# A change to a kernel

A Trainium2 kernel in raw Bass. Each change is traced through the code before it is run; then its result is given, and at the end why.

## The inputs

From the reference program:

~~~python
D_MODEL = 1024
BATCH = 1
SEQ = 512
DEPTH = 1
D_MIX = D_MODEL
HEAD_SIZE = 64
RWKV_DIM = D_MIX // 2
RWKV_HEADS = RWKV_DIM // HEAD_SIZE
POOL_DIM = D_MIX - RWKV_DIM
POOL_WINDOWS = (2, 4, 8, 16)
POOL_GROUPS = len(POOL_WINDOWS)
POOL_GROUP_DIM = POOL_DIM // POOL_GROUPS
DECAY_LORA = max(32, int(round(1.8 * D_MODEL ** 0.5 / 32)) * 32)
AAA_LORA = max(32, int(round(1.8 * D_MODEL ** 0.5 / 32)) * 32)
GATE_LORA = max(32, int(round(0.6 * D_MODEL ** 0.8 / 32)) * 32)
N_DIR = 2
RWKV_IN = 3 * RWKV_DIM + N_DIR * DECAY_LORA + N_DIR * AAA_LORA + GATE_LORA
D_IN = RWKV_IN + POOL_DIM
RWKV_SPLITS = (RWKV_DIM, 2 * RWKV_DIM, 3 * RWKV_DIM,
               3 * RWKV_DIM + N_DIR * DECAY_LORA,
               3 * RWKV_DIM + N_DIR * DECAY_LORA + N_DIR * AAA_LORA)
GN_EPS = 64e-5
RMS_EPS = 1e-5
N_KEYS = 128
N_EXPERTS = N_KEYS * N_KEYS
PEER_HEADS = 8
PEER_TOPK = 16
PEER_QDIM = 256
PEER_KHALF = PEER_QDIM // 2
PEER_BLOCK = 128
DEPTH_2 = 2
CHUNK = 64
def setup_inputs(seed=0):
    out = dict(first_inputs(seed))
    for name, value in second_inputs(seed + 1).items():
        if name != "x":
            out[name + "_2"] = value
    return out
def setup_inputs(seed=0):
    import zlib
    import numpy as np
    out = dict(_drawn_inputs(seed))
    spreads = {}
    factors = {'mem_norm_2': 8.0,
     'gla_gate_b_2': 3.506,
     'gla_out_norm_2': 13.565,
     'mem_qk_norm_2': 8.0,
     'conv_b_2': 2.848}
    for name, (base, spread) in spreads.items():
        noise = np.random.default_rng([zlib.crc32(name.encode()), seed]).standard_normal(out[name].shape)
        drawn = base * np.exp(spread * noise) if base else spread * noise
        out[name] = __import__('jax').numpy.asarray(drawn.astype(out[name].dtype))
    for name, factor in factors.items():
        out[name] = (out[name] * factor).astype(out[name].dtype)
    return out
~~~

## The kernel

This version passes the check below. Parts that the changes do not touch are left out, as marked.

~~~python
from contextlib import ExitStack, contextmanager
import concourse.bass as bass
from concourse import mybir
F32 = mybir.dt.float32
U32 = mybir.dt.uint32
I32 = mybir.dt.int32
ALU = mybir.AluOpType
ACT = mybir.ActivationFunctionType
AX = mybir.AxisListType.X
P = 128
S = 512
ST = S // P
D = 1024
DT = D // P
# ... lines 15 to 29 left out
EPS = 1e-6
MEM = 256
# ... lines 32 to 35 left out
GK = 96
# ... lines 37 to 39 left out
FF = 2816
FT = FF // P
# ... lines 42 to 51 left out
COLUMN_AT = {}
# ... lines 53 to 57 left out
    def __init__(self):
        self.taken = []
    def semaphore(self, nc, name):
        self.taken.append(nc.alloc_semaphore(name=name))
        return self.taken[-1]
# ... lines 63 to 66 left out
def col(c, name, at=0, n=1, parts=P):
    first = COLUMN_AT[name] + at
    return c.cols[0:parts, first:first + n]
# ... lines 70 to 77 left out
            def _(sp):
                sp.dma_start(c.x[:, :, :], x_t).then_inc(loaded, 16)
                sp.dma_start(c.cols[:, :], columns).then_inc(loaded, 16)
                sp.wait_ge(loaded, 32)
# ... lines 82 to 101 left out
            def _(dve):
                nc.vector.memset(c.ones64[:, :], 0.0).then_inc(heads_zeroed, 1)
                dve.wait_ge(heads_zeroed, 1)
                nc.vector.memset(c.ones64[0:HEAD, 0:HEAD], 1.0)
                nc.vector.memset(c.ones64[HEAD:P, HEAD:P], 1.0)
# ... lines 107 to 115 left out
def norm(nc, c, name, src, dst, gain, eps, tiles=DT, n=S, refined=False, parts=None):
    with ExitStack() as ctx:
        sq = ctx.enter_context(nc.sbuf_tensor(f"{name}_sq", [P, tiles, n], F32))
        rms = ctx.enter_context(nc.sbuf_tensor(f"{name}_rms", [P, n], F32))
        inv = ctx.enter_context(nc.sbuf_tensor(f"{name}_inv", [P, n], F32))
        ps = ctx.enter_context(nc.psum_tensor(f"{name}_ps", [P, 512], F32))
        if refined:
            mean = ctx.enter_context(nc.sbuf_tensor(f"{name}_mean", [P, n], F32))
            step = ctx.enter_context(nc.sbuf_tensor(f"{name}_step", [P, n], F32))
            stepped = c.semaphore(nc, f"{name}_stepped")
        high_made = c.semaphore(nc, f"{name}_high_made")
        squared = c.semaphore(nc, f"{name}_squared")
        scaled = c.semaphore(nc, f"{name}_scaled")
        scaled_sq = c.semaphore(nc, f"{name}_pool_squared")
        summed = c.semaphore(nc, f"{name}_summed")
        rooted = c.semaphore(nc, f"{name}_rooted")
        with nc.Block() as block:
# ... lines 133 to 151 left out
            def _(dve):
                nc.vector.memset(c.eps[:, 0:1], eps).then_inc(scaled, 1)
                if refined:
                    dve.wait_ge(rooted, 1)
                    nc.vector.tensor_scalar(mean[:, :], ps[:, 0:n], 1.0 / (tiles * P), eps, ALU.mult, ALU.add).then_inc(stepped, 1)
                    dve.wait_ge(stepped, 1)
                dve.wait_ge(rooted, 2)
                if refined:
                    refine_root(nc, dve, stepped, 1, mean[:, :], inv[:, :], step[:, :])
                for k in range(tiles):
                    nc.vector.scalar_tensor_tensor(out=dst[:, k, :], in0=src[:, k, :], scalar=col(c, gain, k),
                                                   in1=inv[:, :], op0=ALU.mult, op1=ALU.mult).then_inc(scaled, 1)
                if parts:
                    for k in range(tiles):
                        dve.wait_ge(scaled, k + 2)
                        take_high(nc, parts[0][:, k, :], dst[:, k, :]).then_inc(high_made, 1)
            @block.tensor
            def _(pe):
                for k in range(tiles):
                    if k % 2 == 0:
                        pe.wait_ge(squared, k // 2 + 1)
                    else:
                        pe.wait_ge(scaled_sq, k // 2 + 1)
                    last = nc.tensor.matmul(ps[:, 0:n], c.ones[:, :], sq[:, k, :], start=(k == 0), stop=(k == tiles - 1))
                last.then_inc(summed, 1)
F32R = mybir.dt.float32r
def take_high(nc, high, of):
    return nc.vector.tensor_copy(high.bitcast(F32R), of)
def take_low(nc, low, of, high):
    return nc.gpsimd.tensor_tensor(low.bitcast(F32R), of, high, ALU.subtract)
def three_passes(nc, out, w_high, w_low, x_high, x_low, start, stop):
    nc.tensor.matmul(out, w_high.bitcast(F32R), x_high.bitcast(F32R), start=start, stop=False)
    nc.tensor.matmul(out, w_high.bitcast(F32R), x_low.bitcast(F32R), start=False, stop=False)
# ... lines 185 to 193 stand in the diff
        self.high, self.low = ring("high", self.SPLIT), ring("low", self.SPLIT)
        self.loaded = [c.semaphore(nc, f"{name}_loaded{r}") for r in range(self.RAW)]
        self.high_made = c.semaphore(nc, f"{name}_high_made")
        self.low_made = c.semaphore(nc, f"{name}_low_made")
        self.wait_met = c.semaphore(nc, f"{name}_pool_wait_met")
        self.used = c.semaphore(nc, f"{name}_used")
    def load(self, sp, i, b):
        piece = b % self.pieces
        tile = i * (self.turn // self.pieces) + b // self.pieces
        sp.wait_ge(self.low_made, i * self.turn + b + 1)
        source = self.w[bass.ds(tile, 1), :, piece * self.per_piece:(piece + 1) * self.per_piece, :].rearrange("a p k n -> (a p) k n")
        sp.dma_start(self.raw[:, b % self.RAW, :, :], source).then_inc(self.loaded[b % self.RAW], 16)
    def make_high(self, dve, i, b):
        dve.wait_ge(self.loaded[b % self.RAW], (i * (self.turn // self.RAW) + b // self.RAW) * 16 + 16)
        dve.wait_ge(self.used, i * self.turn + b + 1)
        take_high(self.nc, self.high[:, b % self.SPLIT, :, :], self.raw[:, b % self.RAW, :, :]).then_inc(self.high_made, 1)
    def begin_low(self, pool):
        pool.sem_inc(self.low_made, self.RAW)
    def make_low(self, pool, i, b):
        pool.wait_ge(self.high_made, i * self.turn + b + 1)
        pool.sem_inc(self.wait_met, 1)
        s, r = b % self.SPLIT, b % self.RAW
# ... lines 216 to 221 stand in the diff
        for k in range(self.per_piece):
            at = piece * self.per_piece + k
            r = slice(0, rows(at))
            if ready is not None:
                pe.wait_ge(ready, at + 1)
            mm = three_passes(self.nc, out, self.high[r, s, k, :], self.low[r, s, k, :], x_high[r, at, :], x_low[r, at, :],
                              start=(at == 0), stop=(at == self.pieces * self.per_piece - 1))
        mm.then_inc(self.used, 1)
    def ahead(self, make, engine, i, b, last):
        if b + self.SPLIT < self.turn:
            make(engine, i, b + self.SPLIT)
        elif not last:
# ... lines 234 to 239 stand in the diff
    with ExitStack() as ctx:
        weights = SplitWeights(nc, c, ctx, name, w, DT // pieces, pieces, slots * pieces, width=m)
        ps = [ctx.enter_context(nc.psum_tensor(f"{name}_ps{s}", [P, S], F32)) for s in range(slots)]
        kept = c.semaphore(nc, f"{name}_kept")
        with nc.Block() as block:
            @block.sync
            def _(sp):
                with sp.Fori(0, turns) as i:
                    for b in range(slots * pieces):
                        weights.load(sp, i, b)
            @block.gpsimd
            def _(pool):
                weights.begin_low(pool)
                with pool.Fori(0, turns) as i:
                    for b in range(slots * pieces):
                        weights.make_low(pool, i, b)
            @block.vector
            def _(dve):
                with dve.Fori(0, turns) as i:
                    for b in range(slots * pieces):
                        weights.make_high(dve, i, b)
# ... lines 261 to 276 left out
def project_tokens_split(nc, c, name, w, dst, parts, width):
    with ExitStack() as ctx:
        raw, high, low = (ctx.enter_context(nc.sbuf_tensor(f"{name}_{x}", [P, parts, DT, width], F32)) for x in ("raw", "high", "low"))
        ps = [ctx.enter_context(nc.psum_tensor(f"{name}_ps{s}", [P, 512], F32)) for s in range(ST)]
        loaded = [c.semaphore(nc, f"{name}_w_loaded{n}") for n in range(2 * parts)]
        high_made = c.semaphore(nc, f"{name}_high_made")
        low_made = c.semaphore(nc, f"{name}_low_made")
        product = c.semaphore(nc, f"{name}_product")
        kept = c.semaphore(nc, f"{name}_kept")
        half = DT // 2
        with nc.Block() as block:
            @block.sync
            def _(sp):
                for n in range(2 * parts):
                    ks = slice(n % 2 * half, (n % 2 + 1) * half)
                    sp.dma_start(raw[:, n // 2, ks, :], w[n // 2][:, ks, :]).then_inc(loaded[n], 16)
            @block.vector
            def _(dve):
                for n in range(parts * DT):
                    if n % half == 0:
                        dve.wait_ge(loaded[n // half], 16)
                    take_high(nc, high[:, n // DT, n % DT, :], raw[:, n // DT, n % DT, :]).then_inc(high_made, 1)
            @block.gpsimd
            def _(pool):
                for n in range(parts * DT):
                    p, k = n // DT, n % DT
                    pool.wait_ge(high_made, n + 1)
                    take_low(nc, low[:, p, k, :], raw[:, p, k, :], high[:, p, k, :]).then_inc(low_made, 1)
            @block.tensor
            def _(pe):
                for p in range(parts):
                    for k in range(DT):
                        pe.wait_ge(low_made, p * DT + k + 1)
                        for t in range(ST):
# ... lines 311 to 313 left out
                            mm = three_passes(nc, ps[t][:, 0:width], c.h_high[:, k, here], c.h_low[:, k, here], high[:, p, k, :], low[:, p, k, :],
                                              start=(k == 0), stop=(k == DT - 1))
                            if k == DT - 1:
                                mm.then_inc(product, 1)
            @block.scalar
            def _(act):
                for n in range(parts * ST):
# ... lines 321 to 327 stand in the diff
    with ExitStack() as ctx:
        weights = SplitWeights(nc, c, ctx, name, w, k_tiles // pieces, pieces, turn)
        ps = [ctx.enter_context(nc.psum_tensor(f"{name}_ps{s}", [P, S], F32)) for s in range(slots)]
        bank_free = c.semaphore(nc, f"{name}_bank_free")
        y_high = c.semaphore(nc, f"{name}_y_high_done")
        y_low = c.semaphore(nc, f"{name}_y_low_made")
        with nc.Block() as block:
            @block.sync
            def _(sp):
# ... lines 337 to 345 stand in the diff
                    for k in range(k_tiles):
# ... lines 347 to 378 stand in the diff
                    for b in range(turn):
                        s = b // pieces
                        if b % pieces == 0:
# ... lines 382 to 402 stand in the diff
        gated = c.semaphore(nc, f"{name}_gated")
        multiplied = c.semaphore(nc, f"{name}_multiplied")
        ff_split = c.semaphore(nc, f"{name}_ff_high_made")
        ff_met = c.semaphore(nc, f"{name}_ff_wait_met")
# ... lines 407 to 429 stand in the diff
                        if s % 2:
                            act.wait_ge(convolved, j + 1 + slots)
# ... lines 432 to 478 stand in the diff
    slots = 4
    steps = IN_TILES // slots
    with ExitStack() as ctx:
        weights = SplitWeights(nc, c, ctx, "in_w", w, DT, 1, slots)
        ps = [ctx.enter_context(nc.psum_tensor(f"in_ps{s}", [P, S], F32)) for s in range(slots)]
        scale_made = c.semaphore(nc, "in_scale_made")
        kept = c.semaphore(nc, "in_kept")
        shifted = c.semaphore(nc, "in_shifted")
        past_added = c.semaphore(nc, "in_past_added")
        with nc.Block() as block:
            @block.sync
            def _(sp):
                with sp.Fori(0, steps) as i:
                    for s in range(slots):
                        weights.load(sp, i, s)
            @block.gpsimd
            def _(pool):
                weights.begin_low(pool)
                with pool.Fori(0, steps) as i:
                    for s in range(slots):
                        weights.make_low(pool, i, s)
# ... lines 500 to 507 left out
            def _(act):
                act.wait_ge(scale_made, 2)
                with act.Fori(0, steps) as i:
                    for s in range(slots):
                        weights.wait_tile(act, i, s)
                        nc.scalar.activation(tile3(p_t, i * slots + s), ps[s][:, :], ACT.Copy,
                                             scale=keep[:, bass.ds(i * slots + s, 1)]).then_inc(kept, 1)
            @block.vector
            def _(dve):
# ... lines 517 to 522 left out
                def turn_steps(i, last):
# ... lines 524 to 540 left out
def mixer_gates(nc, c, p_t, kk, lw, a, kd, gate, bonus, w_up, a_up, g_up):
    with ExitStack() as ctx:
        wu = ctx.enter_context(nc.sbuf_tensor("gates_w_up", [P, RW], F32))
        au = ctx.enter_context(nc.sbuf_tensor("gates_a_up", [P, RW], F32))
        gu = ctx.enter_context(nc.sbuf_tensor("gates_g_up", [P, 2, RW], F32))
        sq = ctx.enter_context(nc.sbuf_tensor("gates_sq", [P, 2, S], F32))
        length = ctx.enter_context(nc.sbuf_tensor("gates_length", [P, RT, S], F32))
        low = ctx.enter_context(nc.sbuf_tensor("gates_low", [P, 3, S], F32))
        ksum = ctx.enter_context(nc.sbuf_tensor("gates_ksum", [P, 2, S], F32))
        inv = ctx.enter_context(nc.sbuf_tensor("gates_inv", [P, RT, S], F32))
        ps = ctx.enter_context(nc.psum_tensor("gates_ps", [P, 4, S], F32))
# ... lines 552 to 554 left out
        squared = c.semaphore(nc, "gates_squared")
        summed = c.semaphore(nc, "gates_summed")
        rooted = c.semaphore(nc, "gates_rooted")
        unit = c.semaphore(nc, "gates_unit")
# ... lines 559 to 562 left out
        drained = c.semaphore(nc, "gates_drained")
        lw_scaled = c.semaphore(nc, "gates_lw_scaled")
        pairs = c.semaphore(nc, "gates_pairs")
# ... lines 566 to 568 left out
            def _(sp):
                sp.dma_start(wu[:, :], w_up).then_inc(loaded, 16)
                sp.dma_start(au[:, :], a_up).then_inc(loaded, 16)
                sp.dma_start(gu[:, :, :], g_up).then_inc(loaded, 16)
                sp.wait_ge(loaded, 48)
# ... lines 574 to 676 left out
    width = S + 2 * pad
# ... lines 678 to 683 left out
        ps = ctx.enter_context(nc.psum_tensor("pool_ps", [P, 4, S], F32))
# ... lines 685 to 688 left out
        ready = c.semaphore(nc, "pool_ready")
# ... lines 690 to 692 left out
            def _(sp):
                sp.dma_start(w[:, :, :], pool_w).then_inc(loaded, 16)
                sp.dma_start(per[:, :, :], inv_count.partition_broadcast(P)).then_inc(loaded, 16)
                sp.wait_ge(loaded, 32)
# ... lines 697 to 728 left out
            def _(pe):
                pe.wait_ge(loaded, 32)
                for g in range(4):
                    pe.wait_ge(ready, g + 1)
                    nc.tensor.matmul(ps[:, g, :], w[:, g, :], pooled[:, g, :], start=True, stop=True).then_inc(product, 1)
# ... lines 734 to 736 left out
        sq = ctx.enter_context(nc.sbuf_tensor("gn_sq", [P, RT, S], F32))
        rms = ctx.enter_context(nc.sbuf_tensor("gn_rms", [P, RT, S], F32))
        log = ctx.enter_context(nc.sbuf_tensor("gn_log", [P, RT, S], F32))
        spread_eps = ctx.enter_context(nc.sbuf_tensor("gn_spread_eps", [P, RT, S], F32))
        stepped = c.semaphore(nc, "gn_stepped")
        mean = ctx.enter_context(nc.psum_tensor("gn_mean", [P, RT, S], F32))
        var = ctx.enter_context(nc.psum_tensor("gn_var", [P, RT, S], F32))
        summed = c.semaphore(nc, "gn_summed")
        centred = c.semaphore(nc, "gn_centred")
        squared = c.semaphore(nc, "gn_squared")
        spread = c.semaphore(nc, "gn_spread")
        rooted = c.semaphore(nc, "gn_rooted")
# ... lines 749 to 797 left out
    def __init__(self, sem, names, start=0):
        self.sem, self.names, self.next, self.start = sem, names, 0, start
    def begin(self, engine):
        engine.sem_inc(self.sem, self.start)
# ... lines 802 to 816 left out
        def sb(name, shape):
            return ctx.enter_context(nc.sbuf_tensor(f"scan_{name}", shape, F32))
        def two(name, shape):
            return [sb(f"{name}{d}", shape) for d in range(2)]
        def sem(name):
            return c.semaphore(nc, f"scan_{name}")
# ... lines 823 to 840 left out
        ps = [ctx.enter_context(nc.psum_tensor(f"scan_ps{n}", [P, 4, P], F32)) for n in range(8)]
# ... lines 842 to 863 left out
        pair = lambda x: x.rearrange("p c (a d) -> p c a d", a=2)
# ... lines 865 to 1160 left out
    slots = 4
    tiles = 2 * HEADS
    with ExitStack() as ctx:
        weights = SplitWeights(nc, c, ctx, "wq_w", wq, DT, 1, slots)
        keys = ctx.enter_context(nc.sbuf_tensor("wq_keys", [P, slots, KEYS], F32))
        q = ctx.enter_context(nc.sbuf_tensor("wq_q", [P, slots, S], F32))
        ps = [ctx.enter_context(nc.psum_tensor(f"wq_ps{s}", [P, S], F32)) for s in range(slots)]
# ... lines 1168 to 1182 left out
            def _(pool):
                weights.begin_low(pool)
                with pool.Fori(0, tiles // slots) as i:
                    for s in range(slots):
                        weights.make_low(pool, i, s)
            @block.vector
            def _(dve):
                with dve.Fori(0, tiles // slots) as i:
                    for s in range(slots):
                        weights.make_high(dve, i, s)
# ... lines 1193 to 1226 left out
        def sb(name, shape, dt=F32):
            return ctx.enter_context(nc.sbuf_tensor(f"topk_{name}", shape, dt))
        self.nc, self.scores, self.idx, self.gate = nc, scores, idx, gate
# ... lines 1230 to 1243 left out
        self.total = sb("total", [P, HEADS])
# ... lines 1245 to 1261 left out
        rows = found.shape[1]
# ... lines 1263 to 1293 left out
        shape = [P, HEADS, TOPK, TOPK]
        square = lambda x: x[:, :, :].rearrange("p h (a b) -> p h a b", a=TOPK)
# ... lines 1296 to 1332 left out
        def sb(name, shape):
            return ctx.enter_context(nc.sbuf_tensor(f"mem_{name}", shape, F32))
        mem = sb("x", [P, DT, MEM])
        sq = sb("sq", [P, DT, MEM])
        log = sb("log", [P, MEM])
        inv = sb("inv", [P, MEM])
        eps = sb("eps", [P, 1])
        scaled = [c.h[:, 4 * n:4 * n + 4, :].rearrange("p a (b m) -> p (a b) m", m=MEM) for n in range(2)]
# ... lines 1341 to 1378 left out
            def _(dve):
                topk.keep_ranks(dve)
                topk.numbers(dve, 0)
                topk.rows(dve)
                topk.gates(dve, 0)
# ... lines 1384 to 1453 left out
    ahead = SLOTS - 1
    assert rest + BODY == KEYS and groups * group == P and U_TILES == topk.PAUSES
    with ExitStack() as ctx:
        def sb(name, shape, dt=F32):
            return ctx.enter_context(nc.sbuf_tensor(f"eu_{name}", shape, dt))
        def sem(name):
            return c.semaphore(nc, f"eu_{name}")
        u_tiles = u.rearrange("(j p) d -> j p d", p=P)
        halves = c.h[:, :, :].rearrange("p (r a) n -> p r (a n)", r=4)
        raw = halves[:, 0:2, :]
        own_high, own_low = ([sb(f"{x}{s}", [P, DT, P]) for s in range(SLOTS - 1)] for x in ("high", "low"))
        high = [x[:, :, :] for x in own_high] + [c.h_high[:, :, 0:P]]
        low = [x[:, :, :] for x in own_low] + [c.h_low[:, :, 0:P]]
        rows = [topk.scores[:, 0, n * 8:(n + 1) * 8, :].rearrange("p a k -> p (a k)") for n in range(2)]
# ... lines 1468 to 1474 left out
        first = sb("first", [P, 2, group, KEYS])
        second = sb("second", [P, 2, group, KEYS])
        gates = sb("gates", [P, 2, KEYS, CHUNK])
        ps = [ctx.enter_context(nc.psum_tensor(f"eu_ps{n}", [P, 512], F32)) for n in range(2)]
# ... lines 1479 to 1483 left out
        high_made = sem("high_made")
        low_made = sem("low_made")
# ... lines 1486 to 1590 left out
                def make_high(i, b):
                    act.wait_ge(used, i * BODY + b + 1)
                    for n in range(2):
                        act.wait_ge(u_turned, i * (2 * BODY) + 2 * b + n + 1 + 4)
                        nc.scalar.activation(high[b % SLOTS][:, 4 * n:4 * n + 4, :].bitcast(F32R), ps_u[n][:, :, :], ACT.Copy).then_inc(high_made, 1)
# ... lines 1596 to 1694 left out
    ahead = SLOTS - 1
# ... lines 1696 to 1698 left out
        def sb(name, shape, dt=F32):
            return ctx.enter_context(nc.sbuf_tensor(f"ev_{name}", shape, dt))
        def sem(name):
            return c.semaphore(nc, f"ev_{name}")
        v_tiles = v.rearrange("(j p) (k n) -> j p k n", p=P, n=P)
        raw = c.h[:, :, :].rearrange("p (r a) (b n) -> p r (a b) n", r=4, n=P)
        high, low = (sb(x, [P, SLOTS, DT, P]) for x in ("high", "low"))
# ... lines 1706 to 1709 left out
        rows = sb("rows", [P, 4, D])
# ... lines 1711 to 1717 left out
        high_made = sem("high_made")
        low_made = sem("low_made")
# ... lines 1720 to 1732 left out
        added = sem("added")
# ... lines 1734 to 1861 left out
        sq = ctx.enter_context(nc.sbuf_tensor(f"{name}_sq", [P, 2, n], F32))
        log = ctx.enter_context(nc.sbuf_tensor(f"{name}_log", [P, 2, n], F32))
        inv = ctx.enter_context(nc.sbuf_tensor(f"{name}_inv", [P, 2, n], F32))
        gain = ctx.enter_context(nc.sbuf_tensor(f"{name}_gain", [P, tiles], F32))
        ps = [ctx.enter_context(nc.psum_tensor(f"{name}_ps{s}", [P, 512], F32)) for s in range(2)]
        squared = c.semaphore(nc, f"{name}_squared")
        summed = c.semaphore(nc, f"{name}_summed")
# ... lines 1869 to 1871 left out
        scaled = c.semaphore(nc, f"{name}_scaled")
# ... lines 1873 to 1920 left out
        pair = ctx.enter_context(nc.sbuf_tensor("bias_pair", [P, 2], F32))
        ps = [ctx.enter_context(nc.psum_tensor(f"bias_ps{s}", [P, 512], F32)) for s in range(3)]
# ... lines 1923 to 1927 left out
        multiplied = c.semaphore(nc, "bias_multiplied")
        summed = c.semaphore(nc, "bias_summed")
# ... lines 1930 to 1941 left out
            def _(pool):
                nc.gpsimd.memset(flip[:, :], 0.0).then_inc(flip_made, 1)
                pool.wait_ge(flip_made, 1)
                nc.gpsimd.affine_select(out=flip[:, :], in_=flip[:, :], compare_op=ALU.not_equal, fill=1.0,
                                        base=1 - P, pattern=[[1, P]], channel_multiplier=1).then_inc(flip_made, 1)
# ... lines 1947 to 1960 left out
            def _(act):
                nc.scalar.preload_act_table_set("natural_log_exp_and_others")
                act.wait_ge(summed, 1)
                nc.scalar.activation(pair[:, :], ps[2][:, 0:2], ACT.Exp).then_inc(raised, 1)
# ... lines 1965 to 1982 left out
        def sb(name, shape):
            return ctx.enter_context(nc.sbuf_tensor(f"da_{name}", shape, F32))
        def sem(name):
            return c.semaphore(nc, f"da_{name}")
        steps = 2 * ST
# ... lines 1988 to 1991 left out
        low = sb("low", [P, 2, 2])
# ... lines 1993 to 1996 left out
        sq = sb("sq", [P, S])
        inv = sb("inv", [P, S])
        gain = sb("gain", [P, 1])
        ps = [[ctx.enter_context(nc.psum_tensor(f"da_ps{a}{b}", [P, S], F32)) for b in range(2)] for a in range(2)]
# ... lines 2001 to 2139 left out
                def square(e):
                    dve_s.wait(act, h, f"out{e}")
                    act_s.ends(nc.scalar.activation(sq[:, :], out[:, :], ACT.Square), f"sq{e}")
# ... lines 2143 to 2173 left out
        def sb(name_, shape):
            return ctx.enter_context(nc.sbuf_tensor(f"{name}_{name_}", shape, F32))
        def sem(name_):
            return c.semaphore(nc, f"{name}_{name_}")
        vz = sb("vz", [P, MT, MEM_HEADS, P])
        w = sb("w", [P, 2, 2, MEM])
        low = sb("low", [P, 2, 2])
        sums = sb("sums", [P, 2, 2])
        w_t = sb("w_t", [P, 2, 4, P])
        ps = [ctx.enter_context(nc.psum_tensor(f"{name}_ps{a}", [P, 2, S], F32)) for a in range(2)]
# ... lines 2184 to 2194 left out
        summed = sem("summed")
        steps = [(t, s) for t in range(2) for s in range(ST)]
# ... lines 2197 to 2274 left out
        ps = ctx.enter_context(nc.psum_tensor("gg_ps", [P, GH, S], F32))
# ... lines 2276 to 2281 left out
            def _(sp):
                sp.dma_start(gw[:, :], gate_w).then_inc(loaded, 16)
                sp.wait_ge(loaded, 16)
            @block.tensor
            def _(pe):
                pe.wait_ge(loaded, 16)
                for h in range(GH):
                    mm = nc.tensor.matmul(ps[0:GK, h, :], gw[:, h * GK:(h + 1) * GK], gl[0:16, 0, :], start=True, stop=True)
                    mm.then_inc(product, 1)
# ... lines 2291 to 2314 left out
        def sb(name, shape, dt=F32):
            return ctx.enter_context(nc.sbuf_tensor(f"gla_{name}", shape, dt))
        def sem(name):
            return c.semaphore(nc, f"gla_{name}")
# ... lines 2319 to 2336 left out
        sq = sb("sq", [GK, 2, S])
        inv = sb("inv", [GK, S])
# ... lines 2339 to 2346 left out
        ready = sem("masks_ready")
# ... lines 2348 to 2471 left out
def build(nc, a, out):
    with ExitStack() as ctx:
        def sb(name, shape, dt=F32):
            return ctx.enter_context(nc.sbuf_tensor(name, shape, dt))
# ... lines 2476 to 2480 left out
        c.ones = sb("ones", [P, P])
# ... lines 2482 to 2486 left out
        c.eps = sb("eps", [P, 1])
# ... lines 2488 to 2493 left out
        mixed_onto_residual(nc, c, "out0", a["w_out"], DT)
        experts(nc, c, a)
        clear_semaphores(nc, c)
        norm(nc, c, "norm_f", c.x, c.x, "norm_f", RMS_EPS)
        for layer in range(2):
# ... lines 2499 to 2512 stand in the diff
            def _(sp):
                sp.dma_start(out, c.x[:, :, :]).then_inc(stored, 16)
                sp.wait_ge(stored, 16)
@contextmanager
def normed_parts(nc, c, name, eps=EPS, refined=False):
# ... lines 2518 to 2526 stand in the diff
            return ctx.enter_context(nc.sbuf_tensor(f"mix_{name}", shape, F32))
        p_t = sb("p", [P, IN_TILES, S])
        with nc.sbuf_tensor("in_keep", [P, IN_TILES], F32) as keep:
            with normed_parts(nc, c, "norm1", RMS_EPS, refined=True):
                mixer_in(nc, c, a["w_in"], p_t, keep)
        mixer_pool(nc, c, p_t, a["pool_w"], a["inv_count"])
        gate = sb("gate", [P, RT, S])
# ... lines 2534 to 2544 left out
        def _(dve):
            for m in range(RT):
                forward = p_t[:, T_POOL + m, :]
                nc.vector.tensor_tensor(forward, forward, c.y[:, m, :], ALU.add)
def experts(nc, c, a):
    act_d = nc.dram_tensor("expert_act", [KEYS, P, DENSE], F32).ap()
    g_d = nc.dram_tensor("expert_gates", [DENSE // CHUNK, P, KEYS, CHUNK], F32).ap()
    with ExitStack() as ctx:
        def sb(name, shape, dt=F32):
            return ctx.enter_context(nc.sbuf_tensor(f"expert_{name}", shape, dt))
        idx = sb("idx", [P, HEADS * TOPK], I32)
        gate = sb("gate", [P, ST, HEADS * TOPK])
        h_n = sb("h_n", [P, D])
        dots = sb("dots", [P, HEADS * TOPK])
        with nc.sbuf_tensor("scores", [P, ST, 2 * HEADS, KEYS], F32) as scores, normed_parts(nc, c, "norm2", RMS_EPS, refined=True):
# ... lines 2560 to 2565 left out
def attention_layer(nc, c, a, layer):
    with ExitStack() as ctx:
        def sb(name, shape):
            return ctx.enter_context(nc.sbuf_tensor(f"at{layer}_{name}", shape, F32))
        scale = float(HEAD) ** -0.5
# ... lines 2571 to 2582 left out
        else:
# ... lines 2584 to 2592 left out
            low = sb("gate_low", [P, 1, S])
# ... lines 2594 to 2598 left out
def column_tiles(w, width=P, rows=P):
# ... lines 2600 to 2604 left out
    def as_columns(v, width=P):
# ... lines 2606 to 2661 left out
    a["w_out_diff"] = column_tiles(i["w_out_2"][0])
    w = column_tiles(i["w_out_2"][1][:tw], rows=GK)
    w = np.concatenate([w, np.zeros((w.shape[0], P - GK) + w.shape[2:], w.dtype)], 1)
    a["w_out_gla"] = np.concatenate([w, column_tiles(i["w_out_2"][1][tw:])], 2)
# ... lines 2666 to 2675 left out
    inv = [1.0 / (np.clip(t + w // 2, 0, S) - np.clip(t - w // 2, 0, S)) for w in POOL_WINDOWS]
# ... lines 2677 to 2696 left out
~~~

## The check

Each version is built for the chip and then run in the instruction-level simulator with its race detector on. The run must end, and the outputs must be finite and agree with the reference within bounds. A version can fail by a data race, a semaphore race, a deadlock, NaN or inf, wrong values, a read of memory that it has not written, or a refusal by the build. The simulator fills memory that was never written with NaN and refuses most reads of bytes that still belong to an earlier tile.

## Change 1, to the kernel above

~~~diff
--- before.py
+++ after.py
@@ -185,9 +185,9 @@
     return nc.tensor.matmul(out, w_low.bitcast(F32R), x_high.bitcast(F32R), start=False, stop=stop)
 class SplitWeights:
     RAW, SPLIT = 4, 2
-    def __init__(self, nc, c, ctx, name, w, per_piece, pieces, turn, width=P, raw=None):
+    def __init__(self, nc, c, ctx, name, w, per_piece, pieces, turn, width=P, raw=None, side=None):
         def ring(x, slots):
-            return ctx.enter_context(nc.sbuf_tensor(f"{name}_{x}", [P, slots, per_piece, width], F32))
+            return ctx.enter_context(nc.sbuf_tensor(f"{name}_{x}", [P, slots, per_piece, width], F32, side=side))
         assert turn % self.RAW == 0
         self.nc, self.w, self.per_piece, self.pieces, self.turn = nc, w, per_piece, pieces, turn
         self.raw = ring("raw", self.RAW) if raw is None else raw
@@ -216,6 +216,15 @@
         take_low(self.nc, self.low[:, s, :, :], self.raw[:, r, :, :], self.high[:, s, :, :]).then_inc(self.low_made, 1)
     def begin_products(self, pe):
         pe.sem_inc(self.used, self.SPLIT)
+    def prime_sp(self, sp):
+        for b in range(self.RAW):
+            self.load(sp, 0, b)
+    def prime_dve(self, dve):
+        for b in range(self.SPLIT):
+            self.make_high(dve, 0, b)
+    def prime_pool(self, pool):
+        for b in range(self.SPLIT):
+            self.make_low(pool, 0, b)
     def products(self, pe, i, b, out, x_high, x_low, rows=lambda k: P, ready=None):
         pe.wait_ge(self.low_made, i * self.turn + b + 1 + self.RAW)
         piece, s = b % self.pieces, b % self.SPLIT
@@ -234,6 +243,61 @@
             make(engine, i + 1, b + self.SPLIT - self.turn)
     def wait_tile(self, engine, i, tile):
         engine.wait_ge(self.used, i * self.turn + (tile + 1) * self.pieces + self.SPLIT)
+class LateNorm:
+    def __init__(self, nc, c, ctx, name, eps=EPS, refined=False):
+        def sb(x, shape):
+            return ctx.enter_context(nc.sbuf_tensor(f"{name}_{x}", shape, F32, side="right"))
+        def sem(x):
+            return c.semaphore(nc, f"{name}_{x}")
+        self.nc, self.c, self.gain, self.eps, self.refined = nc, c, name, eps, refined
+        self.high, self.low = sb("high", [P, DT, S]), sb("low", [P, DT, S])
+        self.sq, self.total, self.log, self.inv = c.y[:, 6:8, :], c.y[:, 8, :], c.y[:, 9, :], sb("inv", [P, S])
+        self.bias = sb("eps", [P, 1])
+        self.ps = ctx.enter_context(nc.psum_tensor(f"{name}_sum", [P, S], F32))
+        self.bias_set, self.high_made, self.low_made = sem("bias_set"), sem("high_made"), sem("low_made")
+        self.squared, self.added, self.summed, self.rooted = sem("squared"), sem("added"), sem("summed"), sem("rooted")
+        if refined:
+            self.mean, self.refined_ = sb("mean", [P, S]), sem("refined")
+    def begin(self, dve):
+        self.nc.vector.memset(self.bias[:, :], self.eps).then_inc(self.bias_set, 1)
+    def part_high(self, dve, k):
+        self.nc.vector.tensor_scalar(self.high[:, k, :].bitcast(F32R), self.c.x[:, k, :], col(self.c, self.gain, k), None,
+                                     ALU.mult).then_inc(self.high_made, 1)
+    def part_low(self, dve, k):
+        dve.wait_ge(self.high_made, k + 1)
+        self.nc.vector.scalar_tensor_tensor(out=self.low[:, k, :].bitcast(F32R), in0=self.c.x[:, k, :], scalar=col(self.c, self.gain, k),
+                                            in1=self.high[:, k, :], op0=ALU.mult, op1=ALU.subtract).then_inc(self.low_made, 1)
+    def square(self, act, k):
+        if k >= 2:
+            act.wait_ge(self.added, max(k - 2, 1))
+        self.nc.scalar.activation(self.sq[:, k % 2, :], self.c.x[:, k, :], ACT.Square).then_inc(self.squared, 1)
+    def add_square(self, dve, k):
+        if k == 0:
+            return
+        dve.wait_ge(self.squared, k + 1)
+        if k >= 2:
+            dve.wait_ge(self.added, k - 1)
+        before = self.total if k >= 2 else self.sq[:, 0, :]
+        self.nc.vector.tensor_tensor(self.total, before, self.sq[:, k % 2, :], ALU.add).then_inc(self.added, 1)
+    def sum(self, pe):
+        pe.wait_ge(self.added, DT - 1)
+        self.nc.tensor.matmul(self.ps[:, :], self.c.ones[:, :], self.total, start=True, stop=True).then_inc(self.summed, 1)
+    def root(self, act):
+        act.wait_ge(self.bias_set, 1)
+        act.wait_ge(self.summed, 1)
+        self.nc.scalar.activation(self.log, self.ps[:, :], ACT.Ln, scale=1.0 / D, bias=self.bias[:, 0:1]).then_inc(self.rooted, 1)
+        act.wait_ge(self.rooted, 1)
+        self.nc.scalar.activation(self.inv[:, :], self.log, ACT.Exp, scale=-0.5).then_inc(self.rooted, 1)
+    def refine(self, dve):
+        dve.wait_ge(self.rooted, 2)
+        if self.refined:
+            self.nc.vector.tensor_scalar(self.mean[:, :], self.ps[:, :], 1.0 / D, self.eps, ALU.mult, ALU.add).then_inc(self.refined_, 1)
+            dve.wait_ge(self.refined_, 1)
+            refine_root(self.nc, dve, self.refined_, 1, self.mean[:, :], self.inv[:, :], self.log)
+    def last_dve(self, dve):
+        self.part_high(dve, DT - 1)
+        self.part_low(dve, DT - 1)
+        self.add_square(dve, DT - 1)
 def project_split(nc, c, name, w, dst, tiles, m=P, scale=1.0, slots=2):
     pieces = SplitWeights.RAW // slots
     turns = tiles // slots
@@ -321,7 +385,7 @@
                     p, t = n // ST, n % ST
                     act.wait_ge(product, n + 1)
                     nc.scalar.activation(dst[:, t, p * width:(p + 1) * width], ps[t][:, 0:width], ACT.Copy).then_inc(kept, 1)
-def residual_split(nc, c, name, w, k_tiles, high, low, whole=None, rows=lambda k: P):
+def residual_split(nc, c, name, w, k_tiles, high, low, whole=None, rows=lambda k: P, late=None, following=None):
     slots, pieces = 2, 2
     turn = slots * pieces
     turns = DT // slots
@@ -337,9 +401,13 @@
                 with sp.Fori(0, turns) as i:
                     for b in range(turn):
                         weights.load(sp, i, b)
+                if late:
+                    following.prime_sp(sp)
             @block.gpsimd
             def _(pool):
                 weights.begin_low(pool)
+                if late:
+                    following.begin_low(pool)
                 for b in range(2):
                     weights.make_low(pool, 0, b)
                 if whole is not None:
@@ -347,32 +415,47 @@
                         r = slice(0, rows(k))
                         pool.wait_ge(y_high, k + 1)
                         take_low(nc, low[r, k, :], whole[r, k, :], high[r, k, :]).then_inc(y_low, 1)
-                def turn_steps(i, last):
+                for i in range(turns):
                     for b in range(turn):
-                        weights.ahead(weights.make_low, pool, i, b, last)
-                with pool.Fori(0, turns - 1) as i:
-                    turn_steps(i, False)
-                turn_steps(turns - 1, True)
+                        weights.ahead(weights.make_low, pool, i, b, i == turns - 1)
+                        tile = i * slots + b // pieces
+                        if late and b % pieces and tile == DT - 2:
+                            following.prime_pool(pool)
+            if late:
+                @block.scalar
+                def _(act):
+                    nc.scalar.preload_act_table_set("natural_log_exp_and_others")
+                    for k in range(DT - 1):
+                        act.wait_ge(bank_free, k + 1 + slots)
+                        late.square(act, k)
             @block.vector
             def _(dve):
+                def add(tile):
+                    weights.wait_tile(dve, tile // slots, tile % slots)
+                    nc.vector.tensor_tensor(c.x[:, tile, :], ps[tile % slots][:, :], c.x[:, tile, :], ALU.add).then_inc(bank_free, 1)
                 dve.sem_inc(bank_free, slots)
+                if late:
+                    late.begin(dve)
                 for b in range(2):
                     weights.make_high(dve, 0, b)
                 if whole is not None:
                     for k in range(k_tiles):
                         r = slice(0, rows(k))
                         take_high(nc, high[r, k, :], whole[r, k, :]).then_inc(y_high, 1)
-                def turn_steps(i, last):
+                for i in range(turns):
                     for b in range(turn):
-                        weights.ahead(weights.make_high, dve, i, b, last)
+                        weights.ahead(weights.make_high, dve, i, b, i == turns - 1)
+                        tile = i * slots + b // pieces
                         if b % pieces:
-                            s = b // pieces
-                            weights.wait_tile(dve, i, s)
-                            x = tile3(c.x, i * slots + s)
-                            nc.vector.tensor_tensor(x, ps[s][:, :], x, ALU.add).then_inc(bank_free, 1)
-                with dve.Fori(0, turns - 1) as i:
-                    turn_steps(i, False)
-                turn_steps(turns - 1, True)
+                            add(tile)
+                            if late and tile < DT - 1:
+                                dve.wait_ge(bank_free, tile + 1 + slots)
+                                late.part_high(dve, tile)
+                                late.part_low(dve, tile)
+                                if tile:
+                                    late.add_square(dve, tile - 1)
+                            if late and tile == DT - 2:
+                                following.prime_dve(dve)
             @block.tensor
             def _(pe):
                 def turn_steps(i, ready):
@@ -382,21 +465,26 @@
                             pe.wait_ge(bank_free, i * slots + s + 1)
                         weights.products(pe, i, b, ps[s][:, :], high, low, rows, ready if b < pieces else None)
                 weights.begin_products(pe)
+                if late:
+                    following.begin_products(pe)
                 turn_steps(0, y_low if whole is not None else None)
                 with pe.Fori(1, turns) as i:
                     turn_steps(i, None)
-def up_split(nc, c, name, w, conv, ff_high, ff_low):
-    slots = 4
+def up_weights(nc, c, ctx, name, w):
+    room = c.h[:, :, :].rearrange("p (a b) (k n) -> p a (b k) n", a=4, n=P)
+    return SplitWeights(nc, c, ctx, name, w, DT, 1, UP_SLOTS, raw=room, side="right")
+UP_SLOTS = 4
+def up_split(nc, c, name, weights, late, conv, ff_high, ff_low):
+    slots = UP_SLOTS
     pairs = slots // 2
     steps = 2 * FT // slots
     at = COLUMN_AT[conv]
     with ExitStack() as ctx:
-        room = c.h[:, :, :].rearrange("p (a b) (k n) -> p a (b k) n", a=4, n=P)
-        weights = SplitWeights(nc, c, ctx, name, w, DT, 1, slots, raw=room)
         cv = c.y[:, 0:slots, :]
         ff = c.y[:, slots:slots + pairs, :]
         ff_low_made = c.semaphore(nc, f"{name}_ff_low_made")
         ps = [ctx.enter_context(nc.psum_tensor(f"{name}_ps{s}", [P, S], F32)) for s in range(slots)]
+        scaled = c.semaphore(nc, f"{name}_scaled")
         begun = c.semaphore(nc, f"{name}_begun")
         one_back = c.semaphore(nc, f"{name}_one_back")
         convolved = c.semaphore(nc, f"{name}_convolved")
@@ -407,23 +495,29 @@
         with nc.Block() as block:
             @block.sync
             def _(sp):
-                with sp.Fori(0, steps) as i:
+                with sp.Fori(1, steps) as i:
                     for s in range(slots):
                         weights.load(sp, i, s)
             @block.tensor
             def _(pe):
-                weights.begin_products(pe)
-                with pe.Fori(0, steps) as i:
+                def turn_steps(i, first):
                     for s in range(slots):
                         pe.wait_ge(convolved, i * slots + s + 1)
-                        weights.products(pe, i, s, ps[s][:, :], c.h_high, c.h_low)
+                        weights.products(pe, i, s, ps[s][:, :], late.high, late.low, ready=late.low_made if first and s == 0 else None)
+                        if first and s == 0:
+                            late.sum(pe)
+                turn_steps(0, True)
+                with pe.Fori(1, steps) as i:
+                    turn_steps(i, False)
             @block.scalar
             def _(act):
+                late.square(act, DT - 1)
+                late.root(act)
                 nc.scalar.preload_act_table(ACT.Silu)
                 with act.Fori(0, steps) as i:
                     for s in range(slots):
                         j = i * slots + s
-                        weights.wait_tile(act, i, s)
+                        act.wait_ge(scaled, j + 1)
                         act.wait_ge(multiplied, i * pairs + s // 2 + 1)
                         nc.scalar.activation(cv[:, s, :], ps[s][:, :], ACT.Identity, scale=c.cols[:, bass.ds(j + at + 2 * 2 * FT, 1)],
                                              bias=c.cols[:, bass.ds(j + at + 3 * 2 * FT, 1)]).then_inc(begun, 1)
@@ -432,47 +526,56 @@
                             nc.scalar.activation(cv[:, s, :], cv[:, s, :], ACT.Silu).then_inc(gated, 1)
             @block.vector
             def _(dve):
-                dve.sem_inc(convolved, slots)
-                dve.sem_inc(multiplied, pairs)
-                def turn_steps(i, last):
+                def gate(pair, p):
+                    dve.wait_ge(gated, pair + 1)
+                    dve.wait_ge(ff_low_made, pair + 1)
+                    nc.vector.tensor_tensor(ff[:, p, :], cv[:, 2 * p, :], cv[:, 2 * p + 1, :], ALU.mult).then_inc(multiplied, 1)
+                    dve.wait_ge(multiplied, pair + 1 + pairs)
+                    take_high(nc, tile3(ff_high, pair), ff[:, p, :]).then_inc(ff_split, 1)
+                def turn_steps(i, first, last):
                     for s in range(slots):
                         j = i * slots + s
                         weights.ahead(weights.make_high, dve, i, s, last)
+                        weights.wait_tile(dve, i, s)
+                        nc.vector.tensor_tensor(ps[s][:, :], ps[s][:, :], late.inv[:, :], ALU.mult).then_inc(scaled, 1)
+                        if s == 0 and not first:
+                            gate(i * pairs - 1, 1)
+                        if s == 2:
+                            gate(i * pairs, 0)
                         dve.wait_ge(begun, j + 1)
                         nc.vector.scalar_tensor_tensor(out=cv[:, s, 1:S], in0=ps[s][:, 0:S - 1], scalar=c.cols[:, bass.ds(j + at + 2 * FT, 1)],
                                                        in1=cv[:, s, 1:S], op0=ALU.mult, op1=ALU.add).then_inc(one_back, 1)
                         dve.wait_ge(one_back, j + 1)
                         nc.vector.scalar_tensor_tensor(out=cv[:, s, 2:S], in0=ps[s][:, 0:S - 2], scalar=c.cols[:, bass.ds(j + at, 1)],
                                                        in1=cv[:, s, 2:S], op0=ALU.mult, op1=ALU.add).then_inc(convolved, 1)
-                        if s % 2:
-                            pair = i * pairs + s // 2
-                            dve.wait_ge(gated, pair + 1)
-                            dve.wait_ge(ff_low_made, pair + 1)
-                            nc.vector.tensor_tensor(ff[:, s // 2, :], cv[:, s - 1, :], cv[:, s, :], ALU.mult).then_inc(multiplied, 1)
-                            dve.wait_ge(multiplied, pair + 1 + pairs)
-                            take_high(nc, tile3(ff_high, pair), ff[:, s // 2, :]).then_inc(ff_split, 1)
-                for s in range(2):
-                    weights.make_high(dve, 0, s)
-                with dve.Fori(0, steps - 1) as i:
-                    turn_steps(i, False)
-                turn_steps(steps - 1, True)
+                dve.sem_inc(convolved, slots)
+                dve.sem_inc(multiplied, pairs)
+                late.last_dve(dve)
+                late.refine(dve)
+                turn_steps(0, True, False)
+                with dve.Fori(1, steps - 1) as i:
+                    turn_steps(i, False, False)
+                turn_steps(steps - 1, False, True)
+                gate(steps * pairs - 1, 1)
             @block.gpsimd
             def _(pool):
-                def turn_steps(i, last):
+                def turn_steps(i, first, last):
                     for s in range(slots):
                         weights.ahead(weights.make_low, pool, i, s, last)
-                        if s % 2:
-                            pair = i * pairs + s // 2
-                            pool.wait_ge(ff_split, pair + 1)
-                            pool.sem_inc(ff_met, 1)
-                            take_low(nc, tile3(ff_low, pair), ff[:, s // 2, :], tile3(ff_high, pair)).then_inc(ff_low_made, 1)
-                weights.begin_low(pool)
+                        if s == 0 and not first:
+                            take_ff_low(i * pairs - 1, 1)
+                        if s == 2:
+                            take_ff_low(i * pairs, 0)
+                def take_ff_low(pair, p):
+                    pool.wait_ge(ff_split, pair + 1)
+                    pool.sem_inc(ff_met, 1)
+                    take_low(nc, tile3(ff_low, pair), ff[:, p, :], tile3(ff_high, pair)).then_inc(ff_low_made, 1)
                 pool.sem_inc(ff_low_made, pairs)
-                for s in range(2):
-                    weights.make_low(pool, 0, s)
-                with pool.Fori(0, steps - 1) as i:
-                    turn_steps(i, False)
-                turn_steps(steps - 1, True)
+                turn_steps(0, True, False)
+                with pool.Fori(1, steps - 1) as i:
+                    turn_steps(i, False, False)
+                turn_steps(steps - 1, False, True)
+                take_ff_low(steps * pairs - 1, 1)
 def tile3(a, i):
     return a[:, bass.ds(i, 1), :].rearrange("p a t -> p (a t)")
 def mixer_in(nc, c, w, p_t, keep):
@@ -2499,14 +2602,17 @@
             with normed_parts(nc, c, f"attn{layer}"):
                 attention_layer(nc, c, a, layer)
             clear_semaphores(nc, c)
-            if layer == 0:
-                mixed_onto_residual(nc, c, "out1", a["w_out_diff"], DT)
-            else:
-                mixed_onto_residual(nc, c, "out2", a["w_out_gla"], 10, rows=lambda k: GK if k < 8 else P)
-            with nc.sbuf_tensor(f"ff_high{layer}", [P, FT, S], F32) as ff_high, nc.sbuf_tensor(f"ff_low{layer}", [P, FT, S], F32) as ff_low:
-                with normed_parts(nc, c, f"ffn{layer}"):
-                    up_split(nc, c, f"up{layer}", a[f"w_up{layer}"], f"conv{layer}", ff_high, ff_low)
-                residual_split(nc, c, f"down{layer}", a[f"w_down{layer}"], FT, ff_high, ff_low)
+            with ExitStack() as late_room:
+                late = LateNorm(nc, c, late_room, f"ffn{layer}")
+                weights = up_weights(nc, c, late_room, f"up{layer}", a[f"w_up{layer}"])
+                if layer == 0:
+                    mixed_onto_residual(nc, c, "out1", a["w_out_diff"], DT, late=late, following=weights)
+                else:
+                    mixed_onto_residual(nc, c, "out2", a["w_out_gla"], 10, rows=lambda k: GK if k < 8 else P, late=late, following=weights)
+                with nc.sbuf_tensor(f"ff_high{layer}", [P, FT, S], F32) as ff_high, nc.sbuf_tensor(f"ff_low{layer}", [P, FT, S], F32) as ff_low:
+                    up_split(nc, c, f"up{layer}", weights, late, f"conv{layer}", ff_high, ff_low)
+                    late_room.close()
+                    residual_split(nc, c, f"down{layer}", a[f"w_down{layer}"], FT, ff_high, ff_low)
         stored = c.semaphore(nc, "stored")
         with nc.Block() as block:
             @block.sync
@@ -2518,9 +2624,9 @@
     with nc.sbuf_tensor(f"{name}_high", [P, DT, S], F32) as c.h_high, nc.sbuf_tensor(f"{name}_low", [P, DT, S], F32) as c.h_low:
         norm(nc, c, name, c.x, c.h, name, eps, refined=refined, parts=(c.h_high, c.h_low))
         yield
-def mixed_onto_residual(nc, c, name, w, k_tiles, rows=lambda k: P):
+def mixed_onto_residual(nc, c, name, w, k_tiles, rows=lambda k: P, late=None, following=None):
     with nc.sbuf_tensor(f"{name}_y_high", [P, k_tiles, S], F32) as high, nc.sbuf_tensor(f"{name}_y_low", [P, k_tiles, S], F32) as low:
-        residual_split(nc, c, name, w, k_tiles, high, low, whole=c.y, rows=rows)
+        residual_split(nc, c, name, w, k_tiles, high, low, whole=c.y, rows=rows, late=late, following=following)
 def mixer(nc, c, a):
     with ExitStack() as ctx:
         def sb(name, shape):
~~~

### Trace

1. The diff, in order.
- `SplitWeights` gains `side`, passed to `nc.sbuf_tensor`, and `prime_sp`, `prime_dve` and `prime_pool`, which run the first loads and splits of turn 0.
- `LateNorm` is new: right-side `high`, `low`, `inv`, `eps`; scratch in `c.y[:, 6:10, :]`; one PSUM bank; semaphores `bias_set`, `high_made`, `low_made`, `squared`, `added`, `summed`, `rooted`.
- `residual_split` unrolls its Pool and Vector loops. With `late` it adds a Scalar program, parts and squares per tile, and the priming of `following`.
- `up_split` takes `weights` and `late`, starts its loads at turn 1, scales PSUM in place by `late.inv` under `scaled`, and moves the gate by one pair.
- `build` wraps each feed-forward layer in `late_room`, closed before the down projection. `mixed_onto_residual` forwards `late` and `following`.

2. Space. Does the right side overfill SBUF? Late tensors take 2·16384 + 2048 + 4 bytes, the up rings 2·8192, so about 51.2 KB. With `ff_high` and `ff_low` (2·45056) that is about 141.3 KB during `up_split`. The old peak inside `norm` was 90112 + 32768 + 20480 = 143360 bytes beside the same permanent tensors. No growth at that peak. PSUM holds 1 + 4 banks at most here. Space closes.

3. Scratch in `c.y`. Could Scalar overwrite `c.y[:, 6, :]` while Pool still splits it? `square(0)` follows `act.wait_ge(bank_free, k + 1 + slots)`, that is 3, after the add of tile 0. That add waits for tile 0's products, which wait on `ready` up to `k_tiles`, so every `take_low` of `whole` has completed. In layer 1 `k_tiles` is 10, so `c.y` has tiles 8 and 9. `cv` and `ff` use tiles 0 to 5 in `up_split`. No overlap.

4. Priming of `following`. `begin_low` raises its `low_made` to 4, so loads b = 0..3 (waits 1..4) go through. PE raises `used` to 2, meeting `prime_dve`'s waits 1 and 2. Vector reaches `prime_dve` at tile 6. SP gets there after its last own load, which waits for `low_made` 16, that is 12 lows. By tile 6 Pool can make the lows through index 15. `prime_pool` then waits for high 1 and 2 and raises `low_made` to 6. Loads 2 and 3 may land after the block, but `make_high` in `up_split` waits on their own `loaded` semaphores. There is no cycle here.

5. The residual's unrolled loop. `add(tile)` waits `used` through `wait_tile`; PE waits `bank_free` at `i * slots + s + 1`. For tile 6 that is 7, two seeds and five adds (tiles 0 to 4), done at i = 2. `late.part_high` reads `c.x` behind `dve.wait_ge(bank_free, tile + 1 + slots)`, so the same-engine read is covered: the Trainium skill's VectorE page says the pipeline drain alone does not make it safe. `part_low` waits for `high_made` k + 1.

6. The squares' reuse of two slots. `square(k)` waits `added` at max(k − 2, 1). Square 2 and 3 wait for 1 (the add that reads both slots); square 4 waits for 2; square 6 for 4. Each old square is consumed before its slot is rewritten, provided the adds are all issued.

7. Are all adds issued? `add_square(0)` returns without an increment, and `add_square(k)` for k ≥ 1 raises `added` from k − 1 to k. The callers in `residual_split` sit under `if late and tile < DT - 1:` with `if tile: late.add_square(dve, tile - 1)`.
- tile 0: none; tile 1: `add_square(0)`, returns; tile 2: `add_square(1)`, `added` = 1.
- tile 4: `add_square(3)`, `added` = 3.
- tile 6: `add_square(5)`, `added` = 5.
- tile 7: the condition is 7 < 7, false, so no call. The call with argument 6 would have been here.
After the block `added` is 5.

8. Does `up_split` supply number 6? Vector begins with `late.last_dve(dve)`, which calls `part_high(7)`, `part_low(7)` and `add_square(dve, DT - 1)` only. No other printed caller of `add_square` exists, and `last_dve` and both Vector programs are printed in full. So `add_square(6)` is never called.

9. Consequence in `add_square(7)`. `dve.wait_ge(self.squared, k + 1)` asks for 8: Scalar did seven squares in the residual and `late.square(act, 7)` waits only for `added` ≥ 5, which holds, so 8 is reached. Next is `dve.wait_ge(self.added, k - 1)`, asking for 6. `added` stands at 5, and its only incrementer is the instruction behind this wait on this same queue. Vector stops there for ever. PE's `sum` waits for `added` ≥ `DT - 1` = 7, Scalar's `root` waits for `summed`, and Pool waits for Vector's further highs and `ff_split`.

10. Could it come out as wrong values instead? Only if the wait let the last add through without tile 6. It asks for 6 against 5, so the missing term blocks the run before any result.

11. Remaining places, briefly. PE's first products in `up_split` wait on `late.low_made` up to 8, which `part_low(7)` completes, so they are not the blocker. For the moved gate, at turn 1, s = 0, Scalar asks `multiplied` ≥ 3, supplied by `gate(0, 0)` at s = 2 of turn 0; at s = 2 it asks 4, supplied by `gate(1, 1)` at turn 1, s = 0. Scalar reads `ps[s]` only after `scaled`, and Vector's taps wait on `begun`. Nothing else wrong turns up, and the first mixer's `out0` runs with `late` None, so the stall is first met in layer 0's up projection.

12. Weighing. The one fault is the missing sixth increment of `added`; it does not depend on schedule, and no race was found ahead of it. The forecast is that Vector waits for 6 with the count at 5 and the kernel never ends: a deadlock.

Verdict before the run: it deadlocks (chance of passing: 3 in 100).

### Result

The version deadlocked.

~~~text
DeadlockException: Deadlock detected!
simulate(): machine quiescent with 13 timeline(s) still parked — deadlock:
  Core 0: DVE waits for an instruction of its own.
  The program has branches, so an instruction said to be still to come may never run.
  Core 0: DVE is stuck at I-18946 (TensorTensor, kernel.py:281): ffn0_added (Sem104) is 5 and must be >= 6. DVE I-18946 (TensorTensor, kernel.py:281) would add 1, but DVE is stuck at it.
  Core 0: PE is stuck at I-18628 (Matmult, kernel.py:284): ffn0_added (Sem104) is 5 and must be >= 7. DVE I-18946 (TensorTensor, kernel.py:281) would add 1, but DVE is stuck at it.
  Core 0: SP is stuck at I-24234 (FusedRegOps, just before kernel.py:205): up0_low_made (Sem112) is 6 and must be >= 7. PL I-19192 (TensorTensor, kernel.py:181) would add 1, but comes 1 instruction after I-19191, where PL is stuck; 9 more instructions would add to it.
  Core 0: PL is stuck at I-19191 (EventSemaphore, just before kernel.py:181): up0_high_made (Sem111) is 2 and m
~~~

## Trying a fix

Steps 7 to 9 of the trace found this fault: `add_square(6)` is never called. The message's DVE at I-18946, with `ffn0_added` 5 against 6, is step 9's wait in `add_square(7)`, and PE's wait for 7 is `sum`.

~~~diff
--- before.py
+++ after.py
@@ -298,4 +298,5 @@
         self.part_high(dve, DT - 1)
         self.part_low(dve, DT - 1)
+        self.add_square(dve, DT - 2)
         self.add_square(dve, DT - 1)
 def project_split(nc, c, name, w, dst, tiles, m=P, scale=1.0, slots=2):
~~~

The added call waits for `squared` 7, supplied by the residual's square of tile 6, and for `added` 5. It raises `added` to 6; the last add then makes 7, which `sum` needs. Square 7 uses the other slot, whose reader already finished, so no reuse race appears. No space changes. The risk is a second fault in `up_split`'s moved gate or in left-out lines, which the stall hid; the printed counts close. Chance of passing: 83 in 100.

The patched version passed the check.

The pass confirms that the missing call was the fault, and the check found no second fault behind the stall; the patched version was not run on a chip. The patch cures the fault: it restores a term of the sum and gives up no part of the change. Calling `add_square` for tile 6 in `residual_split` after the last add would do as well by the printed code, untried.

## Why change 1 failed

The deciding rule comes from the code and the message: a wait whose only remaining increment stands behind it on its own queue is never met. Before the change, `norm` summed all squares in one loop, `for k in range(tiles)`, so no index could fall between two callers. The count does not depend on timing, so a chip would hang too.

The trace in hindsight. The forecast was right, and steps 7 to 9 decided it. Step 4's `raises low_made to 6` also agrees with the printed `up0_low_made` of 6.

Step 1's `moves the gate by one pair` is too large: by the diff a pair's gate moves one tile later, from s = 1 to s = 2, or from s = 3 to s = 0 of the next turn. Step 3's claim that `c.y` reaches tile 9 is inferred from the 10-tile call, since its allocation is left out. Step 11's gate counts rest on printed lines: the Scalar lines up to `gated` stand in the kernel listing and the diff.

The stall comes before the first scaling, so the failing run tests neither that scaling nor the moved gate. The patched version keeps those lines and passed, which settles them for the simulator only. The trace named no second fault.

To carry over. When counted work is split between a loop and a tail call, list every index that the two handle together, and compare the semaphore's count at the hand-over with the tail's first wait on that semaphore. A wait above that count needs an increment that does not stand behind it. A loop that handles item t − 1 in trip t and skips the last trip is one way to drop an index.
